# A change to a kernel

A Trainium2 kernel in raw Bass. Each change is traced through the code before it is run; then its result is given, and at the end why.

## The inputs

From the reference program:

~~~python
D_MODEL = 2048
BATCH = 1
SEQ = 256
DEPTH = 1
N_MIXERS = 2
GM_WIDTH = D_MODEL
GM_GROUPS = 8
GM_GROUP_DIM = GM_WIDTH // GM_GROUPS
GM_CHUNK = 128
NSA_HEAD_DIM = 128
NSA_HEADS = D_MODEL // NSA_HEAD_DIM
NSA_KV_HEADS = 4
NSA_GQA = NSA_HEADS // NSA_KV_HEADS
CMP_LEN = 32
CMP_STRIDE = 16
SEL_BLK = 64
SEL_TOPN = 16
SEL_LOCAL = 2
WINDOW = 512
Q_BLK = 128
FORCE = 1.0e4
NSA_Q_DIM = NSA_HEADS * NSA_HEAD_DIM
NSA_KV_DIM = NSA_KV_HEADS * NSA_HEAD_DIM
NSA_IN_DIM = NSA_Q_DIM + 6 * NSA_KV_DIM + 3 * NSA_HEADS
N_GROUPS = 4
EXP_PER_GROUP = 8
N_EXPERTS = N_GROUPS * EXP_PER_GROUP
TOP_K = 2
D_EXPERT = 512
MOE_BLK = 256
EPS = 1e-6
NEG = -1e30
kernel_name = "hybrid_gmlp_nsa_hmoe"
_drawn_inputs = setup_inputs
def setup_inputs(seed: int = 0) -> dict:
    key = jax.random.key(seed)
    keys = list(jax.random.split(key, 32))
    def nrm(shape, scale):
        return jax.random.normal(keys.pop(), shape, jnp.float32) * scale
    n_a = (DEPTH + N_MIXERS - 1) // N_MIXERS
    n_b = DEPTH // N_MIXERS
    Dh = NSA_HEAD_DIM
    return {
        "x": nrm((BATCH, SEQ, D_MODEL), 1.0),
        "norm_mix": 1.0 + nrm((DEPTH, D_MODEL), 0.02),
        "norm_ffn": 1.0 + nrm((DEPTH, D_MODEL), 0.02),
        "norm_final": 1.0 + nrm((D_MODEL,), 0.02),
        "a_w_in": nrm((n_a, D_MODEL, 2 * GM_WIDTH), D_MODEL ** -0.5),
        "a_ln_g": 1.0 + nrm((n_a, GM_WIDTH), 0.02),
        "a_ln_b": nrm((n_a, GM_WIDTH), 0.02),
        "a_w_s": nrm((n_a, GM_GROUPS, GM_CHUNK, GM_CHUNK), GM_CHUNK ** -0.5),
        "a_b_s": 1.0 + nrm((n_a, GM_GROUPS, GM_CHUNK), 0.02),
        "a_w_out": nrm((n_a, GM_WIDTH, D_MODEL), GM_WIDTH ** -0.5),
        "b_w_in": nrm((n_b, D_MODEL, NSA_IN_DIM), D_MODEL ** -0.5),
        "b_ck_pe": nrm((n_b, CMP_LEN, Dh), 0.1),
        "b_ck_w1": nrm((n_b, CMP_LEN * Dh, Dh), (CMP_LEN * Dh) ** -0.5),
        "b_ck_w2": nrm((n_b, Dh, Dh), Dh ** -0.5),
        "b_cv_pe": nrm((n_b, CMP_LEN, Dh), 0.1),
        "b_cv_w1": nrm((n_b, CMP_LEN * Dh, Dh), (CMP_LEN * Dh) ** -0.5),
        "b_cv_w2": nrm((n_b, Dh, Dh), Dh ** -0.5),
        "b_w_out": nrm((n_b, NSA_Q_DIM, D_MODEL), NSA_Q_DIM ** -0.5),
        "r_w_group": nrm((DEPTH, D_MODEL, N_GROUPS), D_MODEL ** -0.5),
        "r_b_group": nrm((DEPTH, N_GROUPS), 0.01),
        "r_w_exp": nrm((DEPTH, D_MODEL, N_EXPERTS), D_MODEL ** -0.5),
        "r_b_exp": nrm((DEPTH, N_EXPERTS), 0.01),
        "e_w_gate": nrm((DEPTH, N_EXPERTS, D_MODEL, D_EXPERT), D_MODEL ** -0.5),
        "e_w_up": nrm((DEPTH, N_EXPERTS, D_MODEL, D_EXPERT), D_MODEL ** -0.5),
        "e_w_down": nrm((DEPTH, N_EXPERTS, D_EXPERT, D_MODEL), D_EXPERT ** -0.5),
    }
def setup_inputs(seed=0):
    import zlib
    import numpy as np
    out = dict(_drawn_inputs(seed))
    spreads = {}
    factors = {'norm_final': 7.455,
     'a_ln_g': 20.812,
     'a_ln_b': 18.211,
     'a_b_s': 10.853,
     'r_b_group': 20.909,
     'r_b_exp': 16.46,
     'norm_ffn': 6.285}
    for name, (base, spread) in spreads.items():
        noise = np.random.default_rng([zlib.crc32(name.encode()), seed]).standard_normal(out[name].shape)
        drawn = base * np.exp(spread * noise) if base else spread * noise
        out[name] = jnp.asarray(drawn.astype(out[name].dtype))
    for name, factor in factors.items():
        out[name] = (out[name] * factor).astype(out[name].dtype)
    return out
~~~

## The kernel

This version passes the check below. Parts that the changes do not touch are left out, as marked.

~~~python
from contextlib import ExitStack
import concourse.bass as bass
from concourse import mybir
F32 = mybir.dt.float32
F32R = mybir.dt.float32r
I32 = mybir.dt.int32
U32 = mybir.dt.uint32
BF16 = mybir.dt.bfloat16
ALU = mybir.AluOpType
ACT = mybir.ActivationFunctionType
AX_X = mybir.AxisListType.X
P = 128
EPS = 1e-6
CAP = 32
BIG = 1.0e30
def hybrid_layer(nc, x, norm_mix, norm_ffn, norm_final, w_in, ln_g, ln_b, w_s, b_s, w_out,
                 r_w_group, r_b_group, r_w_exp, r_b_exp, e_gate, e_up, e_down, out):
    _, T, D = x.shape
    NT = T // P
    KD = D // P
    NBLK = 512
    NB = D // NBLK
# ... lines 23 to 25 left out
    NEXP = r_w_exp.shape[2]
# ... lines 27 to 30 left out
    KC = 4
    HC = 8
    NQ = P // CAP
    MAXP = T // CAP
    NCH = 6
# ... lines 36 to 38 left out
    LOOP, LAST_LOOP = 4, 30
# ... lines 40 to 48 left out
    with ExitStack() as ctx:
        def sem(name):
            return ctx.enter_context(nc.semaphore(name))
        def sb(name, shape, dt=F32, stack=ctx):
            return stack.enter_context(nc.sbuf_tensor(name, shape, dt))
# ... lines 54 to 56 left out
        ident = sb("ident", [P, P])
        before = sb("before", [P, P], BF16)
# ... lines 59 to 64 left out
        xeT = part(512, 1024, "p (k j c) -> p k j c", k=KC, j=NQ)
# ... lines 66 to 70 left out
        scatT = part(1920, 2432, "p (a t m) -> p a t m", a=2, t=NT)
        y_sb = part(2432, 2944)
# ... lines 73 to 75 left out
        h_T = part(1920, 2944, "p (k t) -> p k t", k=KC)
# ... lines 77 to 82 left out
        g_mix, g_ffn, bias_s = cols_T[:, 0:KD], cols_T[:, KD:2 * KD], cols_T[:, 2 * KD:2 * KD + GRP]
        g_rows = sb("g_rows", [P, KD])
        v_stats = sb("v_stats", [P, NT, NB, 6])
        v_mean_var = sb("v_mean_var", [P, NT, 2])
# ... lines 87 to 93 stand in the diff
        rank_of = sb("rank_of", [P, NT, NEXP])
        weight_of = sb("weight_of", [P, NT, NEXP])
        count_f = sb("count_f", [P, NEXP])
# ... lines 97 to 104 left out
        rstd_h, rms_h, ssq_h, rstd_o, rms_o, ssq_o = (rows[:, i, :] for i in range(5, 11))
# ... lines 106 to 108 left out
        iota_pass = sb("iota_pass", [P, CAP])
        top = sb("top", [P, NT, 10])
        top_at = sb("top_at", [P, 2, NT, 8], U32)
        with ExitStack() as mixer:
# ... lines 113 to 117 left out
            w_raw = sb("w_raw", [P, 4, 2, NBLK], F32, mixer)
            xT_second = sb("xT_second", [P, 2, KD // 2, T], F32R, mixer)
            w_hi = sb("w_hi", [P, 2, 2, NBLK], F32R, mixer)
            w_lo = sb("w_lo", [P, 2, 2, NBLK], F32R, mixer)
        high_slots = sb("high_slots", [P, 5 * 4096])
        slot += [high_slots[:, i * 4096:(i + 1) * 4096] for i in range(5)]
        acc = sb("acc", [P, NT, D])
        g_final = slot[1][:, 0:D]
        out_square = slot[2]
        g_ln, b_ln = slot[3][:, 0:D], slot[3][:, D:2 * D]
# ... lines 128 to 130 left out
        def xhi(k, n=1):
            return xT_part(0, k, n)
        def xlo(k, n=1):
# ... lines 134 to 149 stand in the diff
        chunk_in = [sem(f"chunk_in{s}") for s in range(NSLOT + 1)]
        wide_in = [[sem(f"wide_in{i}_{w}") for w in range(2)] for i in range(2)]
        last_in = sem("last_in")
        cols_in, cols_ps, cols_done, g_rows_in = sem("cols_in"), sem("cols_ps"), sem("cols_done"), sem("g_rows_in")
        ws_in, router_in, ln_in, final_in = sem("ws_in"), sem("router_in"), sem("ln_in"), sem("final_in")
# ... lines 155 to 172 left out
        xeT_ps, xeT_ready, scat_ps, scatT_ready = sem("xeT_ps"), sem("xeT_ready"), sem("scat_ps"), sem("scatT_ready")
        gu_half, gu_ps, gu_ready, tr_ps = sem("gu_half"), sem("gu_ps"), sem("gu_ready"), sem("tr_ps")
        silu_ready, hT_ready = sem("silu_ready"), sem("hT_ready")
        y_half, y_ps, y_ready = sem("y_half"), sem("y_ps"), sem("y_ready")
        scattered, acc_done = sem("scattered"), sem("acc_done")
        z_first, sel_first, gu_quarter = sem("z_first"), sem("sel_first"), sem("gu_quarter")
        first_part = [sem(f"first_part{i}") for i in range(2)]
        x_sel, x_xe_ps, x_xe, x_xeT_ps, x_xeT = sem("x_sel"), sem("x_xe_ps"), sem("x_xe"), sem("x_xeT_ps"), sem("x_xeT")
        x_scat_ps, x_scatT, x_in_piece, x_used = sem("x_scat_ps"), sem("x_scatT"), sem("x_in_piece"), sem("x_used")
        x_gu, x_tr_ps, x_silu, x_hT, x_y = sem("x_gu"), sem("x_tr_ps"), sem("x_silu"), sem("x_hT"), sem("x_y")
        x_scattered, x_add, x_iota = sem("x_scattered"), sem("x_add"), sem("x_iota")
# ... lines 184 to 192 stand in the diff
            return w_out[0, hc * 2 * P:(hc + 1) * 2 * P, col:col + NBLK].rearrange("(j p) n -> p j n", p=P)
        def expert_chunk(i):
            e, c = i // NCH, i % NCH
# ... lines 196 to 210 left out
        def is_wide(i):
            return LOOP <= i // NCH < LAST_LOOP and i % NCH < 4
        def wide_tile(e, w):
            s = WIDE_SLOTS[e % 2][w]
            both = low_slots[:, s * 4096:(s + 2) * 4096] if s < 5 else high_slots[:, (s - 5) * 4096:(s - 3) * 4096]
            return both.rearrange("p (k n) -> p k n", k=KD)
        earlier = [[j for j in range(i) if buffer_of(j) == buffer_of(i) and not is_wide(j)] for i in range(NCHUNK)]
        def chunk_at(i):
            return buffer_of(i), len(earlier[i])
        def chunk_tile(i):
            where = (slot + [acc[:, :, :].rearrange("p t d -> p (t d)")])[chunk_at(i)[0]]
            return where[:, :].rearrange("p (k n) -> p k n", k=8 if i % NCH < 4 else 2)
# ... lines 223 to 236 left out
        LAST_ADDS = NT * (NEXP - 1)
# ... lines 238 to 240 left out
        def _(sp):
            def load_half(src, n, hc, fresh=False):
                if not fresh:
                    sp.wait_ge(lo_done, HC * n + hc - 3)
                sp.dma_start(w_raw[:, hc % 4, :, :], src).then_inc(raw_in[hc % 4], 16)
            def load_chunk(i):
                sp.dma_start(chunk_tile(i), expert_chunk(i)).then_inc(chunk_in[chunk_at(i)[0]], 16)
            def load_x(lo, hi, landed):
                sp.dma_start(h[:, :, lo:hi], x[0, :, lo:hi].rearrange("(t p) d -> p t d", p=P)).then_inc(landed, 16)
# ... lines 250 to 257 left out
            for n in range(2 * NB):
# ... lines 259 to 263 left out
                if n == NB + 2:
                    sp.wait_ge(ln_done, NT * NB)
# ... lines 266 to 268 left out
            for n in range(NB):
                for hc in range(HC):
                    load_half(w_out_half(n * NBLK, hc), 2 * NB + n, hc)
                if n == 0:
                    sp.wait_ge(yt_ps, KD // 2)
# ... lines 274 to 276 left out
            sp.wait_ge(w_used, 3 * NB * HC - HC // 2)
            load_chunk(7)
            sp.wait_ge(lo_done, 3 * NB * HC)
            load_chunk(8)
            sp.wait_ge(w_used, 3 * NB * HC)
            load_chunk(9)
            load_chunk(10)
            sp.wait_ge(gu_quarter, 1)
# ... lines 285 to 288 left out
            sp.wait_ge(gu_half, 1)
# ... lines 290 to 293 left out
            def load_when_free(i):
                e, c = divmod(earlier[i][-1], NCH)
                sp.wait_ge((gu_half, gu_half, gu_ps, gu_ps, y_half, y_ps)[c], e + 1)
                load_chunk(i)
            def load_wide(e, w):
                sp.dma_start(wide_tile(e, w), (e_gate, e_up)[w][0, e].rearrange("(p k) n -> p k n", k=KD)
                             ).then_inc(wide_in[e % 2][w], 16)
            for i in range(IN_ACC + 4, NCH * LOOP):
                load_when_free(i)
            for e in range(LOOP, LAST_LOOP):
                sp.wait_ge(gu_ps, e - 1)
                if e == LOOP + 1:
                    sp.wait_ge(gu_half, LOOP)
                load_wide(e, 0)
                if e == LOOP:
                    sp.wait_ge(gu_ps, LOOP)
                if e == LOOP + 1:
                    sp.wait_ge(y_ps, LOOP)
                load_wide(e, 1)
                load_when_free(NCH * e + 4)
                load_when_free(NCH * e + 5)
            for e in range(LAST_LOOP, NEXP):
                sp.wait_ge(gu_ps, e - 1)
                for c in range(4):
                    load_chunk(NCH * e + c)
                sp.wait_ge(y_half, e)
                load_chunk(NCH * e + 4)
                sp.wait_ge(y_ps, e)
                i = NCH * e + 5
                if e < NEXP - 1:
                    load_chunk(i)
                else:
                    for b in range(2):
                        sp.dma_start(chunk_tile(i)[:, b, :], expert_chunk(i)[:, b, :]
# ... lines 328 to 339 stand in the diff
            pool.memset(eps_col[:, :], EPS).then_inc(consts, 1)
            pool.wait_ge(ones_ready, 1)
            pool.affine_select(out=ident[:, :], in_=ones[:, :], compare_op=ALU.is_equal, fill=0.0, base=0,
# ... lines 343 to 362 left out
            pool.tensor_tensor(w_router[:, :, :], w_router[:, :, :], g_ffn.unsqueeze(2).to_broadcast([P, KD, NR]),
                               ALU.mult).then_inc(router_w_ready, 1)
# ... lines 365 to 368 left out
            pool.tensor_tensor(w2, w1, e21, ALU.mult).then_inc(w2_done, 1)
            pool.tensor_tensor(hot1, hot1, w1.unsqueeze(2).to_broadcast([P, NT, NEXP]), ALU.mult).then_inc(w2_done, 1)
            pool.wait_ge(w2_done, 2)
            pool.tensor_tensor(hot2, hot2, w2.unsqueeze(2).to_broadcast([P, NT, NEXP]), ALU.mult).then_inc(w2_done, 1)
            pool.wait_ge(w2_done, 3)
            pool.tensor_tensor(weight_of[:, :, :], hot1, hot2, ALU.add).then_inc(weights_ready, 1)
# ... lines 375 to 382 left out
            for p in range(1, MAXP):
                then_step(pool.tensor_scalar(above, count_f[:, :], float(CAP * p), None, ALU.is_gt))
                then_step(pool.tensor_tensor(n_x, n_x, above, ALU.add))
            then_step(pool.tensor_copy(run[0], n_x))
            shift, a = 1, 0
            while shift < NEXP:
                then_step(pool.tensor_copy(run[1 - a], run[a]))
                then_step(pool.tensor_tensor(run[1 - a][:, shift:NEXP], run[a][:, shift:NEXP],
                                             run[a][:, 0:NEXP - shift], ALU.add))
# ... lines 392 to 402 stand in the diff
            act.dma_start(col_rows[0:KD, :], norm_mix.rearrange("a (k p) -> (a k) p", p=P)).then_inc(cols_in, 16)
            act.dma_start(col_rows[KD:2 * KD, :], norm_ffn.rearrange("a (k p) -> (a k) p", p=P)).then_inc(cols_in, 16)
            act.dma_start(col_rows[2 * KD:2 * KD + GRP, :], b_s[0]).then_inc(cols_in, 16)
            def hi_half(n, hc, fresh=False):
# ... lines 407 to 409 left out
                act.copy(w_hi[:, hc % 2, :, :], w_raw[:, hc % 4, :, :]).then_inc(hi_done, 1)
            def gelu_block(n, parity, dst, done):
                act.wait_ge(w_used, HC * (n + 1))
                for t in range(NT):
                    act.activation(dst(t), Z[parity][t][:, :], ACT.Gelu_apprx_tanh,
                                   scale=rstd_x[:, t:t + 1]).then_inc(done, 1)
            def square_x(t):
                act.activation(v[:, t, :], h[:, t, :], ACT.Square, accum_out=ssq_x[:, t:t + 1]).then_inc(sumsq_x_done, 1)
            def x_hi(k):
                act.wait_ge(xt_ps, k + 1)
                act.activation(xhi(k), X[k % 4][:, 0:T], ACT.Copy, scale=g_mix[:, k:k + 1]).then_inc(xt_hi, 1)
            act.wait_ge(cols_ps, 1)
            act.copy(cols_T[:, :], Z[0][0][:, 0:2 * KD + GRP]).then_inc(cols_done, 1)
            act.wait_ge(cols_done, 1)
            for j in range(2):
                x_hi(j)
                act.wait_ge(raw_in[0], 16)
                act.copy(w_hi[:, 0, j, :], w_raw[:, 0, j, :]).then_inc((hi_first, hi_done)[j], 1)
# ... lines 428 to 439 left out
            act.activation(rms_x, ssq_x, ACT.Sqrt, scale=1.0 / D, bias=eps_col[:, :]).then_inc(rms_x_done, 1)
# ... lines 441 to 461 left out
            for hc in range(2, HC):
                hi_half(n, hc)
                if hc == 2:
                    act.wait_ge(var_done, NT)
                    act.activation(std_v, v_mean_var[:, :, 1], ACT.Sqrt, bias=eps_col[:, :]).then_inc(std_done, 1)
# ... lines 467 to 506 left out
            def sumsq_h_of(t, b):
                act.wait_ge(h_done, NT * b + t + 1)
                act.activation(square[t], h[:, t, b * NBLK:(b + 1) * NBLK], ACT.Square,
                               accum_out=sumsq_h[:, t, b:b + 1]).then_inc(sumsq_h_done, 1)
# ... lines 511 to 513 left out
            def hT_first(b):
                act.wait_ge(ht_ps, 2 * b + 1)
                act.copy(h_T[:, 0:2, :], X[0][:, :].rearrange("p (k t) -> p k t", k=2)).then_inc(ht_act, 1)
# ... lines 517 to 526 left out
            act.copy(h_T[:, :, 0:P], X[0][:, :].rearrange("p (k t) -> p k t", k=KC)).then_inc(ht_act, 1)
            sumsq_h_of(1, NB - 1)
            act.wait_ge(ssq_h_done, 1)
            act.activation(rms_h, ssq_h, ACT.Sqrt, scale=1.0 / D, bias=eps_col[:, :]).then_inc(rms_h_done, 1)
# ... lines 531 to 535 left out
            def copy_xe(e):
# ... lines 537 to 539 left out
                act.copy(xe, XE[:, :]).then_inc(xe_ready, 1)
            def copy_scatT(e):
                act.wait_ge(scat_ps, e + 1)
                if e > 1:
                    act.wait_ge(scattered, NT * (e - 1))
                act.copy(scatT[:, e % 2, :, :], XE[:, 0:NT * P].rearrange("p (a t) -> p a t", a=NT)).then_inc(scatT_ready, 1)
            def copy_gu(e):
                act.wait_ge(gu_ps, e + 1)
                act.copy(gu, GU[:, 0:256]).then_inc(gu_ready, 1)
            def gate_silu(e):
                act.wait_ge(tr_ps, e + 1)
                act.activation(silu_g[:, :, :], TRG.rearrange("p (b c) -> p b c", b=2)[:, :, 0:2 * CAP], ACT.Silu
                               ).then_inc(silu_ready, 1)
            def copy_y(e):
# ... lines 554 to 560 stand in the diff
                    copy_xe(e + 1)
                gate_silu(e)
                if e == NEXP - 1:
                    act.activation(unused[:, 3:4], eps_col[:, :], ACT.Sqrt)
# ... lines 565 to 569 left out
            def extra_pass(i):
                e = act.value_load(pass_e_i[0:1, bass.ds(i, 1)], min_val=0, max_val=NEXP - 1)
                act.wait_ge(x_xe_ps, i + 1)
                act.copy(xe, XE[:, :]).then_inc(x_xe, 1)
                act.wait_ge(x_scat_ps, i + 1)
                act.copy(scatT[:, 0, :, :], XE[:, 0:NT * P].rearrange("p (a t) -> p a t", a=NT)).then_inc(x_scatT, 1)
                for k in range(KD):
                    for g in range(2):
                        act.wait_ge(x_used, XUSED * i + 2 * k + g + 1)
                        src = (e_gate, e_up)[g][0, e, :, :]
# ... lines 580 to 582 left out
                act.copy(gu, GU[:, 0:256]).then_inc(x_gu, 1)
# ... lines 584 to 586 left out
                for m in range(FT * NB):
                    f, j = m // NB, m % NB
                    act.wait_ge(x_used, XUSED * i + 2 * KD + m + 1)
                    src = e_down[0, e, (f // 2) * 256:(f // 2 + 1) * 256, j * NBLK:(j + 1) * NBLK]
                    act.dma_start(x_piece, src.rearrange("(p b) n -> p b n", b=2)[:, f % 2, :]).then_inc(x_in_piece, 16)
                act.wait_ge(x_used, XUSED * i + XUSED + 1)
                act.copy(y_sb, Y[:, :]).then_inc(x_y, 1)
            def restore():
                act.wait_ge(r_xe_ps, 1)
                act.copy(xe, XE[:, :]).then_inc(r_xe, 1)
                act.wait_ge(r_scat_ps, 1)
                act.copy(scatT[:, BREAK % 2, :, :], XE[:, 0:NT * P].rearrange("p (a t) -> p a t", a=NT)
                         ).then_inc(r_scatT, 1)
            copy_xe(0)
            copy_scatT(0)
            for e in range(BREAK):
                expert(e)
# ... lines 604 to 628 stand in the diff
            def lo_half(n, hc):
                dve.wait_ge(hi_done, HC * n + hc + 1)
                dve.tensor_tensor(w_lo[:, hc % 2, :, :], w_raw[:, hc % 4, :, :],
                                  w_hi[:, hc % 2, :, :].bitcast(F32), ALU.subtract).then_inc(lo_done, 1)
            def x_lo(k):
                dve.wait_ge(xt_hi, k + 1)
                dve.scalar_tensor_tensor(out=xlo(k), in0=X[k % 4][:, 0:T], scalar=g_mix[:, k:k + 1],
                                         in1=xhi(k).bitcast(F32), op0=ALU.mult, op1=ALU.subtract).then_inc(xt_lo, 1)
# ... lines 637 to 665 left out
            for t in range(NT):
                dve.bn_aggr(v_mean_var[:, t, :], v_stats[:, t, :, :].rearrange("p a b -> p (a b)")).then_inc(var_done, 1)
# ... lines 668 to 673 left out
            def norm_v(i):
                t, b = i % NT, i // NT
                cols = slice(b * NBLK, (b + 1) * NBLK)
                dve.scalar_tensor_tensor(out=v[:, t, cols], in0=v[:, t, cols], scalar=v_mean_var[:, t, 0:1],
                                         in1=g_ln[:, cols], op0=ALU.subtract, op1=ALU.mult).then_inc(ln_step, 1)
                dve.wait_ge(ln_step, NT * NB + 2 + i)
                dve.scalar_tensor_tensor(out=v[:, t, cols], in0=v[:, t, cols], scalar=rstd_v[:, t:t + 1],
                                         in1=b_ln[:, cols], op0=ALU.mult, op1=ALU.add).then_inc(ln_done, 1)
# ... lines 682 to 685 left out
            def gate_v(b):
                for t in range(NT):
                    dve.wait_ge(u_ready, NT * b + t + 1)
                    dve.wait_ge(sv_done, NT * (b + 1))
                    cols = slice(b * NBLK, (b + 1) * NBLK)
                    dve.tensor_tensor(v[:, t, cols], u[:, b % 2, t, :], v[:, t, cols], ALU.mult).then_inc(y_done, 1)
# ... lines 692 to 720 left out
            def add_x(b):
                dve.wait_ge(w_used, HC * (2 * NB + b + 1))
                for t in range(NT):
                    cols = slice(b * NBLK, (b + 1) * NBLK)
                    dve.tensor_tensor(h[:, t, cols], Z[b % 2][t][:, :], h[:, t, cols], ALU.add).then_inc(h_done, 1)
# ... lines 726 to 733 left out
            for t in range(NT):
                cols = slice((NB - 1) * NBLK, NB * NBLK)
# ... lines 736 to 739 left out
                dve.tensor_tensor(h[:, t, cols], Z[(NB - 1) % 2][t][:, :], h[:, t, cols], ALU.add).then_inc(h_done, 1)
            dve.wait_ge(ht_ps, 2 * NB)
            dve.tensor_copy(h_T[:, :, P:2 * P], X[1][:, :].rearrange("p (k t) -> p k t", k=KC)).then_inc(ht_dve, 1)
            dve.wait_ge(sumsq_h_done, NT * NB)
            dve.tensor_reduce(ssq_h, sumsq_h[:, :, :], AX_X, ALU.add).then_inc(ssq_h_done, 1)
# ... lines 745 to 778 left out
            for i, (hot, values) in enumerate(((hot1, masked), (hot2, masked2))):
# ... lines 780 to 786 left out
                if i == 0:
                    for t in range(NT):
                        dve.scalar_tensor_tensor(out=masked2[:, t, :], in0=hot1[:, t, :], scalar=-2 * BIG,
                                                 in1=masked[:, t, :], op0=ALU.mult, op1=ALU.add).then_inc(r_step, 1)
            dve.tensor_tensor(mask[:, :, :], hot1, hot2, ALU.add).then_inc(mask_done, 1)
            dve.wait_ge(mask_done, 1)
            dve.tensor_scalar(off, mask[:, :, :], -1000.0, 1000.0, ALU.mult, ALU.add).then_inc(r_step, 1)
# ... lines 794 to 828 left out
            g_of = g_rows[:, :].rearrange("p (b k) -> p k b", k=KC).unsqueeze(3).to_broadcast([P, KC, NQ, CAP])
            def scale_xeT(e):
                dve.wait_ge(xeT_ps, e + 1)
                dve.tensor_tensor(xeT[:, :, :, :], TRX[:, :].rearrange("p (b j c) -> p b j c", b=KC, j=NQ), g_of,
                                  ALU.mult).then_inc(xeT_ready, 1)
            def make_hT(e):
                dve.wait_ge(silu_ready, e + 1)
                dve.tensor_tensor(hT[:, :, :], silu_g[:, :, :],
                                  TRG.rearrange("p (b c) -> p b c", b=2)[:, :, 2 * CAP:4 * CAP], ALU.mult
                                  ).then_inc(hT_ready, 1)
            def add_out(e, t):
                dve.wait_ge(scattered, NT * e + t + 1)
                dve.tensor_tensor(acc[:, t, :], OUT[:, :], (acc if e else h)[:, t, :], ALU.add).then_inc(acc_done, 1)
# ... lines 842 to 853 stand in the diff
                then_step(dve.tensor_tensor(pass_cmp, iota_cap[:, 0:MAXX].unsqueeze(2).to_broadcast([P, MAXX, NEXP]),
                                            run, ALU.is_ge))
                then_step(dve.tensor_reduce(pass_t[:, :], pass_cmp, AX_X, ALU.add))
                then_step(dve.tensor_copy(pass_e_i[:, :], pass_t[:, :]))
                then_step(dve.tensor_tensor(pass_cmp, pass_cmp, rx[:, 0, :].unsqueeze(1).to_broadcast([P, MAXX, NEXP]),
                                            ALU.mult))
                then_step(dve.tensor_reduce(pass_t[:, :], pass_cmp, AX_X, ALU.add))
                then_step(dve.tensor_tensor(pass_t[:, :], iota_cap[:, 0:MAXX], pass_t[:, :], ALU.subtract))
                dve.tensor_scalar(pass_rank[:, :], pass_t[:, :], float(CAP), float(CAP), ALU.mult, ALU.add
                                  ).then_inc(passes_ready, 1)
                dve.wait_ge(passes_ready, 1)
            def flush():
                list_passes()
                for t in range(NT):
                    dve.wait_ge(f_scattered, t + 1)
                    dve.tensor_tensor(acc[:, t, :], OUT[:, :], acc[:, t, :], ALU.add).then_inc(f_add, 1)
            def restore():
                dve.memset(y_sb, 0.0).then_inc(r_y, 1)
# ... lines 872 to 878 left out
                dve.tensor_tensor(xeT[:, :, :, :], TRX[:, :].rearrange("p (b j c) -> p b j c", b=KC, j=NQ), g_of,
                                  ALU.mult).then_inc(r_xeT, 1)
# ... lines 881 to 887 left out
            def extra_pass(i):
# ... lines 889 to 901 left out
                dve.tensor_tensor(xeT[:, :, :, :], TRX[:, :].rearrange("p (b j c) -> p b j c", b=KC, j=NQ), g_of,
                                  ALU.mult).then_inc(x_xeT, 1)
                dve.wait_ge(x_silu, i + 1)
                dve.tensor_tensor(hT[:, :, :], silu_g[:, :, :],
                                  TRG.rearrange("p (b c) -> p b c", b=2)[:, :, 2 * CAP:4 * CAP], ALU.mult
                                  ).then_inc(x_hT, 1)
                for t in range(NT):
                    dve.wait_ge(x_scattered, NT * i + t + 1)
                    dve.tensor_tensor(acc[:, t, :], OUT[:, :], acc[:, t, :], ALU.add).then_inc(x_add, 1)
# ... lines 911 to 913 left out
            choose(1)
            for e in range(BREAK):
                expert(e)
# ... lines 917 to 941 stand in the diff
            for _ in range(WARM):
                pe.matmul(Z[1][0][:, 0:P], ones[:, :], ones[:, :], start=True, stop=True)
            pe.wait_ge(consts, IDENT_READY)
            pe.wait_ge(cols_in, 16 * 3)
            pe.transpose(Z[0][0][:, 0:2 * KD + GRP], col_rows[:, :], ident[0:2 * KD + GRP, 0:2 * KD + GRP]
                         ).then_inc(cols_ps, 1)
            def transpose_x(k):
                pe.wait_ge(x_first if k < 2 else x_in[k * P // NBLK], 16)
                if k >= 4:
                    pe.wait_ge(xt_lo, k - 3)
                for t in range(NT):
                    ins = pe.transpose(X[k % 4][:, t * P:(t + 1) * P], h[:, t, k * P:(k + 1) * P], ident[:, :])
# ... lines 954 to 1064 left out
            for b in range(NB):
# ... lines 1066 to 1076 left out
                column_block(2 * NB + b, b % 2, (lambda k: pe.wait_ge(yt_lo, k // 2 + 1)) if b == 0 else None, midway,
                             last=(b == NB - 1))
# ... lines 1079 to 1105 left out
            def gather(e, m=0):
                if e == 0:
                    pe.wait_ge(sel_first, 1)
                else:
                    pe.wait_ge(sel_ready, 2 * m + (e + 1))
                    pe.wait_ge(scatT_ready, 2 * m + e)
                for t in range(NT):
                    if e == 0 and t == 1:
                        pe.wait_ge(sel_ready, 1)
                    for j in range(NB):
                        ins = pe.matmul(XE[j * CAP:(j + 1) * CAP, :], sel[:, e % 2, t, :], gather_columns(t, j),
                                        start=(t == 0), stop=(t == NT - 1))
                ins.then_inc(xe_ps, 1)
            def transpose_xe(e, m=0):
                pe.wait_ge(xe_ready, 2 * m + (e + 1))
                if e:
                    pe.wait_ge(xeT_ready, 2 * m + e)
                for b in range(KC):
                    ins = pe.transpose(TRX[:, b * P:(b + 1) * P], xe.rearrange("p (c k) -> p k c", k=KC)[:, b, :],
                                       ident[:, :])
                ins.then_inc(xeT_ps, 1)
                pe.wait_ge(scat_ready, 2 * m + (e + 1))
                for t in range(NT):
                    ins = pe.transpose(XE[:, t * P:(t + 1) * P], scat[:, t, :, :].rearrange("p q c -> p (q c)"), ident[:, :])
                ins.then_inc(scat_ps, 1)
            def wait_chunk(i, m=0):
                s, before_it = chunk_at(i)
                per_turn = 16 if i % NCH < 4 else 32
# ... lines 1134 to 1160 stand in the diff
                    ins = pe.transpose(TRG[:, b * P:(b + 1) * P], gu.rearrange("p (c b) -> p b c", b=2)[:, b, :],
                                       ident[:, :])
                ins.then_inc(tr_ps, 1)
            def down(e, m=0):
                pe.wait_ge(hT_ready, 2 * m + (e + 1))
                if e:
                    pe.wait_ge(y_ready, 2 * m + e)
                for c in range(2):
                    i = NCH * e + 4 + c
# ... lines 1170 to 1175 stand in the diff
                                            chunk_tile(i)[:, b, j * NBLK:(j + 1) * NBLK],
                                            start=(c == 0 and b == 0), stop=(c == 1 and b == 1))
                    ins.then_inc((y_half, y_ps)[c], 1)
            def scatter(e, t, m=0):
                if t == 0:
                    pe.wait_ge(y_ready, 2 * m + (e + 1))
                    pe.wait_ge(scatT_ready, 2 * m + (e + 1))
                if NT * e + t:
                    pe.wait_ge(acc_done, 2 * NT * m + (NT * e + t))
                for j in range(NB):
# ... lines 1186 to 1213 stand in the diff
                pe.wait_ge(y_ready, BREAK)
                pe.wait_ge(xeT_ready, BREAK + 1)
                pe.wait_ge(scatT_ready, BREAK + 1)
                for t in range(NT):
                    if t == 0:
                        pe.wait_ge(acc_done, NT * (BREAK - 1))
                    else:
                        pe.wait_ge(f_add, t)
                    for j in range(NB):
                        rows_j = slice(j * CAP, (j + 1) * CAP)
                        ins = pe.matmul(O[j], scatT[rows_j, (BREAK - 1) % 2, t, :], y_sb[rows_j, :], start=True, stop=True)
# ... lines 1225 to 1248 left out
            def extra_pass(i):
# ... lines 1250 to 1278 left out
                for m in range(FT * NB):
                    f, j = m // NB, m % NB
                    pe.wait_ge(x_in_piece, XIN * i + 16 * (2 * KD + m + 1))
                    pe.matmul(Y[j * CAP:(j + 1) * CAP, :], hT[:, f % 2, (f // 2) * CAP:(f // 2 + 1) * CAP],
# ... lines 1283 to 1285 left out
                for t in range(NT):
                    pe.wait_ge(x_add, NT * i + t + 1)
                    for j in range(NB):
                        rows_j = slice(j * CAP, (j + 1) * CAP)
                        ins = pe.matmul(O[j], scatT[rows_j, 0, t, :], y_sb[rows_j, :], start=True, stop=True)
                    ins.then_inc(x_scattered, 1)
            pe.sem_inc(x_used, 1)
            gather(0)
            transpose_xe(0)
            for e in range(BREAK):
# ... lines 1296 to 1304 stand in the diff
    import numpy as _np
    import concourse.bacc as _bacc
    from concourse.bass_utils import run_bass_kernel_spmd as _run
    nc = _bacc.Bacc("TRN2", target_bir_lowering=False, num_devices=1)
    arrays, args = {}, []
    for name in _INS:
        a = _np.ascontiguousarray(inputs[name])
        arrays[f"in_{name}"] = a
        args.append(nc.dram_tensor(f"in_{name}", a.shape, mybir.dt.from_np(a.dtype), kind="ExternalInput").ap())
    out = nc.dram_tensor("out_h", inputs["x"].shape, F32, kind="ExternalOutput").ap()
# ... lines 1315 to 1317 left out
~~~

## The check

Each version is built for the chip and then run in the instruction-level simulator with its race detector on. The run must end, and the outputs must be finite and agree with the reference within bounds. A version can fail by a data race, a semaphore race, a deadlock, NaN or inf, wrong values, a read of memory that it has not written, or a refusal by the build. The simulator fills memory that was never written with NaN and refuses most reads of bytes that still belong to an earlier tile.

## Change 1, to the kernel above

~~~diff
--- before.py
+++ after.py
@@ -87,7 +87,8 @@
         rows = sb("rows", [P, 12, NT])
         unused = sb("unused", [P, 4])
         sumsq_h = sb("sumsq_h", [P, NT, NB])
-        sumsq_o = sb("sumsq_o", [P, NT, NB])
+        sumsq_o = sb("sumsq_o", [P, NT, 3])
+        o_stats, o_mean_var = v_stats[:, :, 0:2, :], v_mean_var
         eps_col = sb("eps_col", [P, 1])
         iota_e = sb("iota_e", [P, NT, NEXP])
         mask = sb("mask", [P, NT, NEXP], BF16)
@@ -134,16 +135,19 @@
             return xT_part(1, k, n)
         OUT = ctx.enter_context(nc.psum_tensor("scattered_out", [P, NB * NBLK], F32))
         bank = [OUT[:, i * NBLK:(i + 1) * NBLK] for i in range(4)]
-        bank += [ctx.enter_context(nc.psum_tensor(f"bank{i}", [P, NBLK], F32)) for i in range(4, 8)]
+        PAIR = ctx.enter_context(nc.psum_tensor("pair", [P, 2 * NBLK], F32))
+        bank += [PAIR[:, i * NBLK:(i + 1) * NBLK] for i in range(2)]
+        bank += [ctx.enter_context(nc.psum_tensor(f"bank{i}", [P, NBLK], F32)) for i in range(6, 8)]
         Z = [[bank[0], bank[1]], [bank[2], bank[3]]]
         X = bank[4:8]
         L = bank[6:8]
         R = bank[7]
         COUNTS = slice(128, 128 + NEXP)
         O = bank[0:4]
-        XE, GU, TRX, Y = bank[4], bank[5], bank[6], bank[7]
+        XE, TRX, GU, Y = bank[4], bank[5], bank[6], bank[7]
         TRG = GU[:, 256:512]
-        O_LAST = [XE, GU, TRX, Y]
+        FINAL = [[XE, TRX, O[0], O[1]], [O[2], O[3], GU, Y]]
+        FINAL_PAIR = [PAIR[:, :], OUT[:, 2 * NBLK:4 * NBLK]]
         x_in = [sem(f"x_in{q}") for q in range(NB)]
         x_first, hi_first, lo_first, ones_ready = sem("x_first"), sem("hi_first"), sem("lo_first"), sem("ones_ready")
         raw_in = [sem(f"raw_in{s}") for s in range(4)]
@@ -184,9 +188,11 @@
         f_scattered, f_add = sem("f_scattered"), sem("f_add")
         r_sel, r_xe_ps, r_xe, r_xeT_ps, r_xeT = sem("r_sel"), sem("r_xe_ps"), sem("r_xe"), sem("r_xeT_ps"), sem("r_xeT")
         r_scat_ps, r_scatT, r_y, r_next = sem("r_scat_ps"), sem("r_scatT"), sem("r_y"), sem("r_next")
-        acc_g_done, out_ready_act = sem("acc_g_done"), sem("out_ready_act")
-        ssq_o_done, ssq_o_sum, rms_o_done, rstd_o_done, out_ready, out_stored = (
-            sem("ssq_o_done"), sem("ssq_o_sum"), sem("rms_o_done"), sem("rstd_o_done"), sem("out_ready"), sem("out_stored"))
+        y_last_act, y_last_dve, final_ps = sem("y_last_act"), sem("y_last_dve"), sem("final_ps")
+        scaled_act, out_ready, out_ready_pool = sem("scaled_act"), sem("out_ready"), sem("out_ready_pool")
+        ssq_act, part_act, o_step, part_dve, rms_o_done, rstd_o_done, out_stored = (
+            sem("ssq_act"), sem("part_act"), sem("o_step"), sem("part_dve"), sem("rms_o_done"), sem("rstd_o_done"),
+            sem("out_stored"))
         def w_in_half(col, hc):
             return w_in[0, hc * 2 * P:(hc + 1) * 2 * P, bass.ds(col, NBLK)].rearrange("(j p) n -> p j n", p=P)
         def w_out_half(col, hc):
@@ -328,12 +334,21 @@
                                      ).then_inc((chunk_in[chunk_at(i)[0]], last_in)[b], 16)
             sp.wait_ge(gu_ps, NEXP - 1)
             sp.dma_start(g_final, norm_final.rearrange("(a d) -> a d", a=1).partition_broadcast(P)).then_inc(final_in, 16)
-            for t in range(NT):
-                for j in range(2):
-                    sp.wait_ge((out_ready, out_ready_act)[j], t + 1)
-                    cols = slice(j * D // 2, (j + 1) * D // 2)
-                    sp.dma_start(out[0, t * P:(t + 1) * P, cols], acc[:, t, cols]).then_inc(out_stored, 16)
-            sp.wait_ge(out_stored, 16 * NT * 2)
+            def store_blocks(t, j, n):
+                cols = slice(j * NBLK, (j + n) * NBLK)
+                sp.dma_start(out[0, t * P:(t + 1) * P, cols], acc[:, t, cols]).then_inc(out_stored, 16)
+            sp.wait_ge(out_ready, 1)
+            store_blocks(0, 0, 2)
+            sp.wait_ge(out_ready, 2)
+            sp.wait_ge(out_ready_pool, 1)
+            store_blocks(0, 2, 2)
+            sp.wait_ge(out_ready, 3)
+            store_blocks(1, 0, 2)
+            sp.wait_ge(out_ready, 4)
+            store_blocks(1, 2, 1)
+            sp.wait_ge(out_ready_pool, 2)
+            store_blocks(1, 3, 1)
+            sp.wait_ge(out_stored, 16 * 5)
         @block.gpsimd
         def _(pool):
             pool.memset(ones[:, :], 1.0).then_inc(ones_ready, 1)
@@ -392,11 +407,10 @@
                 shift, a = 2 * shift, 1 - a
             pool.tensor_copy(n_extra_i[:, :], run[a][:, NEXP - 1:NEXP]).then_inc(extra_ready, 1)
             pool.wait_ge(final_in, 16)
+            last = slice((NB - 1) * NBLK, D)
             for t in range(NT):
-                for j in range(NB):
-                    cols = slice(j * NBLK, (j + 1) * NBLK)
-                    pool.wait_ge(acc_done, LAST_ADDS + NB * t + j + 1)
-                    pool.tensor_tensor(h[:, t, cols], acc[:, t, cols], g_final[:, cols], ALU.mult).then_inc(acc_g_done, 1)
+                pool.wait_ge(scaled_act, t + 1)
+                pool.tensor_tensor(acc[:, t, last], h[:, t, last], g_final[:, last], ALU.mult).then_inc(out_ready_pool, 1)
         IDENT_READY, ALL_CONSTS = 2, 6
         @block.scalar
         def _(act):
@@ -554,7 +568,10 @@
                 act.wait_ge(y_ps, e + 1)
                 if e:
                     act.wait_ge(scattered, NT * e)
-                act.copy(y_sb, Y[:, :]).then_inc(y_ready, 1)
+                if e < NEXP - 1:
+                    act.copy(y_sb, Y[:, :]).then_inc(y_ready, 1)
+                else:
+                    act.copy(y_sb[:, 0:NBLK // 2], Y[:, 0:NBLK // 2]).then_inc(y_last_act, 1)
             def expert(e):
                 copy_gu(e)
                 if e + 1 < NEXP:
@@ -604,25 +621,37 @@
             extra_passes(act, flush, extra_pass, restore)
             for e in range(BREAK, NEXP):
                 expert(e)
-            def square_out(t, j):
-                act.wait_ge(acc_done, LAST_ADDS + NB * t + j + 1)
-                act.activation(out_square[:, t * D + j * NBLK:t * D + (j + 1) * NBLK], acc[:, t, j * NBLK:(j + 1) * NBLK],
-                               ACT.Square, accum_out=sumsq_o[:, t, j:j + 1]).then_inc(ssq_o_done, 1)
-            def scale_out(t):
-                act.wait_ge(ssq_o_sum, t + 1)
-                act.activation(rms_o[:, t:t + 1], ssq_o[:, t:t + 1], ACT.Sqrt, scale=1.0 / D,
-                               bias=eps_col[:, :]).then_inc(rms_o_done, 1)
+            def square_pair(t):
+                act.wait_ge(final_ps, NB * t + 2)
+                act.activation(out_square[:, 0:2 * NBLK], FINAL_PAIR[t], ACT.Square, accum_out=sumsq_o[:, t, 0:1]
+                               ).then_inc(ssq_act, 1)
+            def part_of_mean(t, i, src, bias):
+                act.activation(sumsq_o[:, t, i:i + 1], src, ACT.Identity, scale=1.0 / D, bias=bias).then_inc(part_act, 1)
+            def root_out(t, dve_blocks, other):
+                act.wait_ge(part_dve, t + 1)
+                act.activation(rms_o[:, t:t + 1], ssq_o[:, t:t + 1], ACT.Sqrt, scale=dve_blocks * NBLK / D, bias=other
+                               ).then_inc(rms_o_done, 1)
+            def scale_last(t):
                 act.wait_ge(rstd_o_done, t + 1)
-                act.wait_ge(acc_g_done, NB * (t + 1))
-                act.activation(acc[:, t, D // 2:D], h[:, t, D // 2:D], ACT.Copy, scale=rstd_o[:, t:t + 1]
-                               ).then_inc(out_ready_act, 1)
-            for j in range(NB):
-                square_out(0, j)
-            square_out(1, 0)
-            scale_out(0)
-            for j in range(1, NB):
-                square_out(1, j)
-            scale_out(1)
+                act.activation(h[:, t, (NB - 1) * NBLK:D], FINAL[t][NB - 1][:, :], ACT.Copy, scale=rstd_o[:, t:t + 1]
+                               ).then_inc(scaled_act, 1)
+            square_pair(0)
+            act.wait_ge(ssq_act, 1)
+            part_of_mean(0, 1, sumsq_o[:, 0, 0:1], eps_col[:, :])
+            act.wait_ge(part_act, 1)
+            root_out(0, 2, sumsq_o[:, 0, 1:2])
+            square_pair(1)
+            act.wait_ge(ssq_act, 2)
+            part_of_mean(1, 1, sumsq_o[:, 1, 0:1], eps_col[:, :])
+            act.wait_ge(final_ps, NB + 3)
+            act.activation(out_square[:, 0:NBLK], FINAL[1][2][:, :], ACT.Square, accum_out=sumsq_o[:, 0, 2:3]).then_inc(ssq_act, 1)
+            scale_last(0)
+            act.wait_ge(ssq_act, 3)
+            act.wait_ge(part_act, 2)
+            part_of_mean(1, 2, sumsq_o[:, 0, 2:3], sumsq_o[:, 1, 1:2])
+            act.wait_ge(part_act, 3)
+            root_out(1, 1, sumsq_o[:, 1, 2:3])
+            scale_last(1)
         @block.vector
         def _(dve):
             dve.sem_inc(x_add, 1)
@@ -842,12 +871,14 @@
             def expert(e):
                 if e > 0:
                     add_out(e - 1, 0)
+                if e == NEXP - 1:
+                    add_out(e - 1, 1)
                 make_hT(e)
                 if e + 1 < NEXP:
                     scale_xeT(e + 1)
                 if e + 2 < NEXP:
                     choose(e + 2)
-                if e > 0:
+                if 0 < e < NEXP - 1:
                     add_out(e - 1, 1)
             def list_passes():
                 run = rx[:, RUN, :].unsqueeze(1).to_broadcast([P, MAXX, NEXP])
@@ -917,25 +948,36 @@
             extra_passes(dve, flush, extra_pass, restore)
             for e in range(BREAK, NEXP):
                 expert(e)
-            def last_add(t, j):
-                dve.wait_ge(scattered, NT * (NEXP - 1) + NB * t + j + 1)
-                cols = slice(j * NBLK, (j + 1) * NBLK)
-                dve.tensor_tensor(acc[:, t, cols], (O, O_LAST)[t][j][:, :], acc[:, t, cols], ALU.add).then_inc(acc_done, 1)
-            def scale_out(t):
-                dve.wait_ge(ssq_o_done, NB * (t + 1))
-                dve.tensor_reduce(ssq_o[:, t:t + 1], sumsq_o[:, t, :], AX_X, ALU.add).then_inc(ssq_o_sum, 1)
+            dve.wait_ge(y_ps, NEXP)
+            dve.wait_ge(scattered, LAST_ADDS)
+            dve.tensor_copy(y_sb[:, NBLK // 2:NBLK], Y[:, NBLK // 2:NBLK]).then_inc(y_last_dve, 1)
+            def part_of_mean(t, blocks):
+                for i, j in enumerate(blocks):
+                    dve.wait_ge(final_ps, NB * t + j + 1)
+                    dve.bn_stats(o_stats[:, t, i, :], FINAL[t][j][:, :]).then_inc(o_step, 1)
+                dve.wait_ge(o_step, (2, 4)[t])
+                dve.bn_aggr(o_mean_var[:, t, :], o_stats[:, t, 0:len(blocks), :].rearrange("p a b -> p (a b)")
+                            ).then_inc(o_step, 1)
+                dve.wait_ge(o_step, (3, 5)[t])
+                dve.scalar_tensor_tensor(out=ssq_o[:, t:t + 1], in0=o_mean_var[:, t, 0:1], scalar=o_mean_var[:, t, 0:1],
+                                         in1=o_mean_var[:, t, 1:2], op0=ALU.mult, op1=ALU.add).then_inc(part_dve, 1)
+            def rstd_out(t):
                 dve.wait_ge(rms_o_done, t + 1)
                 dve.reciprocal(rstd_o[:, t:t + 1], rms_o[:, t:t + 1]).then_inc(rstd_o_done, 1)
                 dve.wait_ge(rstd_o_done, t + 1)
-                dve.wait_ge(acc_g_done, NB * (t + 1))
-                dve.tensor_scalar(acc[:, t, 0:D // 2], h[:, t, 0:D // 2], rstd_o[:, t:t + 1], None, ALU.mult
-                                  ).then_inc(out_ready, 1)
-            for j in range(NB):
-                last_add(0, j)
-            for j in range(NB):
-                last_add(1, j)
-            scale_out(0)
-            scale_out(1)
+            def scale_blocks(t, j, src):
+                cols = slice(j * NBLK, j * NBLK + src.shape[1])
+                dve.scalar_tensor_tensor(out=acc[:, t, cols], in0=src, scalar=rstd_o[:, t:t + 1],
+                                         in1=g_final[:, cols], op0=ALU.mult, op1=ALU.mult).then_inc(out_ready, 1)
+            part_of_mean(0, (2, 3))
+            rstd_out(0)
+            dve.wait_ge(final_in, 16)
+            scale_blocks(0, 0, FINAL_PAIR[0])
+            scale_blocks(0, 2, FINAL[0][2][:, :])
+            part_of_mean(1, (NB - 1,))
+            rstd_out(1)
+            scale_blocks(1, 0, FINAL_PAIR[1])
+            scale_blocks(1, 2, FINAL[1][2][:, :])
         @block.tensor
         def _(pe):
             pe.wait_ge(ones_ready, 1)
@@ -1134,27 +1176,30 @@
                 pe.wait_ge(chunk_in[s], per_turn * m + 16 * (before_it + 1))
                 if i in (IN_ACC + 2, IN_ACC + 3):
                     pe.wait_ge(first_part[i - IN_ACC - 2], 16)
+            def gate_up_half(e, a, m=0):
+                if a == 0:
+                    pe.wait_ge(xeT_ready, 2 * m + (e + 1))
+                    if e:
+                        pe.wait_ge(hT_ready, 2 * m + e)
+                if is_wide(NCH * e):
+                    tiles = [wide_tile(e, w)[:, 8 * a:8 * (a + 1), :] for w in range(2)]
+                    for w in range(2 if a == 0 else 0):
+                        pe.wait_ge(wide_in[e % 2][w], 16 * m + 16 * ((e - LOOP) // 2 + 1))
+                else:
+                    tiles = [chunk_tile(NCH * e + 2 * a), chunk_tile(NCH * e + 2 * a + 1)]
+                    wait_chunk(NCH * e + 2 * a, m)
+                    wait_chunk(NCH * e + 2 * a + 1, m)
+                for k in range(8):
+                    for c in range(NQ):
+                        ins = pe.matmul(GU[c * CAP:(c + 1) * CAP, 0:256], xeT[:, k % KC, 2 * a + k // KC, :],
+                                        tiles[c // 2][:, k, (c % 2) * 256:(c % 2 + 1) * 256],
+                                        start=(a == 0 and k == 0), stop=(a == 1 and k == 7))
+                    if e == 0 and a == 0 and k == 3:
+                        ins.then_inc(gu_quarter, 1)
+                ins.then_inc((gu_half, gu_ps)[a], 1)
             def gate_up(e, m=0):
-                pe.wait_ge(xeT_ready, 2 * m + (e + 1))
-                if e:
-                    pe.wait_ge(hT_ready, 2 * m + e)
                 for a in range(2):
-                    if is_wide(NCH * e):
-                        tiles = [wide_tile(e, w)[:, 8 * a:8 * (a + 1), :] for w in range(2)]
-                        for w in range(2 if a == 0 else 0):
-                            pe.wait_ge(wide_in[e % 2][w], 16 * m + 16 * ((e - LOOP) // 2 + 1))
-                    else:
-                        tiles = [chunk_tile(NCH * e + 2 * a), chunk_tile(NCH * e + 2 * a + 1)]
-                        wait_chunk(NCH * e + 2 * a, m)
-                        wait_chunk(NCH * e + 2 * a + 1, m)
-                    for k in range(8):
-                        for c in range(NQ):
-                            ins = pe.matmul(GU[c * CAP:(c + 1) * CAP, 0:256], xeT[:, k % KC, 2 * a + k // KC, :],
-                                            tiles[c // 2][:, k, (c % 2) * 256:(c % 2 + 1) * 256],
-                                            start=(a == 0 and k == 0), stop=(a == 1 and k == 7))
-                        if e == 0 and a == 0 and k == 3:
-                            ins.then_inc(gu_quarter, 1)
-                    ins.then_inc((gu_half, gu_ps)[a], 1)
+                    gate_up_half(e, a, m)
             def transpose_gu(e, m=0):
                 pe.wait_ge(gu_ready, 2 * m + (e + 1))
                 for b in range(2):
@@ -1170,6 +1215,7 @@
                     wait_chunk(i, m)
                     for b in range(2):
                         if i == NCHUNK - 1 and b == 1:
+                            put_acc(1, 2)
                             pe.wait_ge(last_in, 16)
                         for j in range(NB):
                             ins = pe.matmul(Y[j * CAP:(j + 1) * CAP, :], hT[:, b, c * CAP:(c + 1) * CAP],
@@ -1186,28 +1232,46 @@
                     rows_j = slice(j * CAP, (j + 1) * CAP)
                     ins = pe.matmul(O[j], scatT[rows_j, e % 2, t, :], y_sb[rows_j, :], start=True, stop=True)
                 ins.then_inc(scattered, 1)
-            def last_scatter(e):
-                pe.wait_ge(y_ready, e + 1)
-                pe.wait_ge(scatT_ready, e + 1)
+            def put_acc(t, j):
+                pe.matmul(FINAL[t][j][:, :], ident[:, :], acc[:, t, j * NBLK:(j + 1) * NBLK], start=True, stop=False)
+            def last_scatter(t, j):
+                rows_j = slice(j * CAP, (j + 1) * CAP)
+                pe.matmul(FINAL[t][j][:, :], scatT[rows_j, (NEXP - 1) % 2, t, :], y_sb[rows_j, :], start=False, stop=True
+                          ).then_inc(final_ps, 1)
+            def last_expert():
+                e = NEXP - 1
+                scatter(e - 1, 0)
+                scatter(e - 1, 1)
+                pe.wait_ge(scatT_ready, NEXP)
+                pe.wait_ge(xeT_ready, NEXP)
+                put_acc(0, 0)
+                put_acc(0, 1)
+                gate_up_half(e, 0)
                 pe.wait_ge(acc_done, LAST_ADDS)
-                for t in range(NT):
-                    for j in range(NB):
-                        rows_j = slice(j * CAP, (j + 1) * CAP)
-                        pe.matmul((O, O_LAST)[t][j][:, :], scatT[rows_j, e % 2, t, :], y_sb[rows_j, :],
-                                  start=True, stop=True).then_inc(scattered, 1)
+                for t, j in ((0, 2), (0, 3), (1, 0), (1, 1)):
+                    put_acc(t, j)
+                gate_up_half(e, 1)
+                transpose_gu(e)
+                down(e)
+                pe.wait_ge(y_last_act, 1)
+                pe.wait_ge(y_last_dve, 1)
+                for j in range(NB):
+                    last_scatter(0, j)
+                for j in range(NB - 1):
+                    last_scatter(1, j)
+                put_acc(1, NB - 1)
+                last_scatter(1, NB - 1)
             def expert(e, m=0):
                 gate_up(e, m)
                 if e > 0:
                     scatter(e - 1, 0, m)
-                if e + 1 < NEXP:
-                    gather(e + 1, m)
+                gather(e + 1, m)
                 transpose_gu(e, m)
-                if e + 1 < NEXP:
-                    transpose_xe(e + 1, m)
-                if e == NEXP - 1:
+                transpose_xe(e + 1, m)
+                if e == NEXP - 2:
                     scatter(e - 1, 1, m)
                 down(e, m)
-                if 0 < e < NEXP - 1:
+                if 0 < e < NEXP - 2:
                     scatter(e - 1, 1, m)
             def flush():
                 pe.wait_ge(passes_ready, 1)
@@ -1296,9 +1360,9 @@
                 expert(e)
             extra_passes(pe, flush, extra_pass, restore)
             looped_experts()
-            for e in range(LAST_LOOP, NEXP):
+            for e in range(LAST_LOOP, NEXP - 1):
                 expert(e)
-            last_scatter(NEXP - 1)
+            last_expert()
 _INS = ["x", "norm_mix", "norm_ffn", "norm_final", "a_w_in", "a_ln_g", "a_ln_b", "a_w_s", "a_b_s", "a_w_out",
         "r_w_group", "r_b_group", "r_w_exp", "r_b_exp", "e_w_gate", "e_w_up", "e_w_down"]
 def kernel(**inputs):
~~~

### Trace

1. The diff, hunk by hunk.
- `sumsq_o` becomes [P, NT, 3]; `o_stats` and `o_mean_var` alias `v_stats` and `v_mean_var`.
- PSUM: `PAIR` covers banks 4 and 5. XE=4, TRX=5, GU=6, Y=7. `FINAL[0]` = banks 4, 5, 0, 1 and `FINAL[1]` = banks 2, 3, 6, 7.
- New semaphores: `y_last_act`, `y_last_dve`, `final_ps`, `scaled_act`, `out_ready_pool`, `ssq_act`, `part_act`, `o_step`, `part_dve`.
- SP: five stores out of `acc`.
- Pool: `acc[:, t, last] = h * g_final` after `scaled_act`.
- ACT `copy_y`: for e=31 it copies `Y[:, 0:256]` only.
- ACT tail: squares, roots and scaling read `FINAL` in PSUM.
- DVE `expert`: `add_out(30, 1)` moves ahead of `make_hT(31)`.
- DVE tail: copy of `Y[:, 256:512]`, `bn_stats`, scaling from PSUM.
- PE: `gate_up` split in halves; `put_acc(1, 2)` inside `down`; new `last_expert`; `expert` conditions move to `NEXP - 2`.

2. Constants: NT=2, NB=4, NBLK=512, NEXP=32, CAP=32, LAST_ADDS=62. PSUM holds 4 + 2 + 1 + 1 = 8 banks, the same total as before. `put_acc` is an fp32 matmul of SBUF `ident` by a 512-column slice of SBUF `acc`, with one bank of output, so the operands are legal. The Pool instruction touches SBUF only. `scale_blocks` has one PSUM tensor input.

3. The PE's scatters at the end. The loop now runs `expert(30)` only. It calls `scatter(29, 0)`. Since `e == NEXP - 2`, it calls `scatter(29, 1)` before `down`, and skips the later call. `scattered` is then 60. `last_expert` issues `scatter(30, 0)`, which waits `y_ready >= 31` and `acc_done >= 60`, then `scatter(30, 1)`, which waits `acc_done >= 61`. `scattered` ends at 62.
Does DVE reach these counts? In `expert(30)` it does `add_out(29, 0)` (59), `make_hT(30)`, `scale_xeT(31)` and `add_out(29, 1)` (60). In `expert(31)` it does `add_out(30, 0)` (waits `scattered >= 61`, gives 61) and `add_out(30, 1)` (waits 62, gives 62). `make_hT(30)` needs only `transpose_gu(30)` and the ACT silu, both ahead of `down(30)`. No cycle forms here.

4. `put_acc(0, 0)` and `put_acc(0, 1)` read `acc[:, 0, 0:1024]` and write banks 4 and 5.
- The last writer of `acc[:, 0, :]` is `add_out(30, 0)`, covered by the `acc_done >= 61` wait in `scatter(30, 1)`.
- Bank 4's last reader is `copy_scatT(31)`, covered by `pe.wait_ge(scatT_ready, NEXP)`.
- Bank 5's last reader is `scale_xeT(31)`, covered by `pe.wait_ge(xeT_ready, NEXP)`.
The next four `put_acc` calls write banks 0 to 3 after `pe.wait_ge(acc_done, LAST_ADDS)`, when both DVE reads of `OUT` are complete. These accesses are ordered.

5. `put_acc(1, 2)` writes all of bank 6 (GU and TRG) at `i == NCHUNK - 1`, `b == 1` in `down(31)`. Could a reader still be there? `copy_gu(31)` is behind `gu_ready`, waited on in `transpose_gu`. `gate_silu(31)` precedes `make_hT(31)` through `silu_ready`. `down` opens with `pe.wait_ge(hT_ready, ... e + 1)` = 32. All readers are done. Its `start=True` clears bits in bank 6 only, so the open group in Y (bank 7) keeps adding.

6. The split copy of Y for e=31. On ACT:
`act.wait_ge(y_ps, e + 1)` (32), `act.wait_ge(scattered, NT * e)` (62), then `act.copy(y_sb[:, 0:NBLK // 2], Y[:, 0:NBLK // 2])`.
On DVE:
`dve.wait_ge(y_ps, NEXP)` (32), `dve.wait_ge(scattered, LAST_ADDS)` (62), then `dve.tensor_copy(y_sb[:, NBLK // 2:NBLK], Y[:, NBLK // 2:NBLK])`.
`Y` is `bank7`, [128, 512] fp32, one 2 KiB bank. Both reads span all 128 partitions, so all four quadrants. Does anything order the two?
- `scattered` stood at 62 long before (step 3), so both are released by the same increment, the last matmul of `down(31)` raising `y_ps` to 32.
- The DVE instruction before the copy is `make_hT(31)`, since `scale_xeT`, `choose` and the second `add_out` are skipped at e=31. It waits on `silu_ready`, which ACT raises before `copy_y`, so it says nothing about the ACT copy.
- `y_last_act` and `y_last_dve` are waited on only by the PE. Neither engine waits for the other's.
- The call of `copy_y` inside ACT's `expert` is in lines left out; `copy_y` itself is printed whole and holds no such wait.
The Trainium skill, "PSUM — Partial Sum Buffer", states that two different engines on one bank and quadrant at once collide, a ScalarE read against a VectorE read included, even on disjoint columns, and that PSUM must be guarded by bank and not by address. The two halves of bank 7 are read with no order between them: a PSUM bank conflict.

7. After the copies. The PE waits for both semaphores before `last_scatter`, so `y_sb` is whole. `put_acc(1, 3)` overwrites bank 7 only after both reads. `final_ps` counts 1 to 4 for t=0 and 5 to 8 for t=1. Successive `last_scatter` calls use different row tiles, but each goes to its own bank. Each adds with `start=False` onto bits set by its `put_acc`, and no later `start=True` touches those banks.

8. Tail for t=0. ACT `square_pair(0)` reads banks 4 and 5 after `final_ps >= 2`. DVE `bn_stats` reads banks 0 and 1 after 3 and 4. `o_step` runs 1, 2, then 3 from `bn_aggr`, matching the waits (2, 3). DVE's `scale_blocks(0, 0)` on banks 4 and 5 follows `rms_o_done >= 1`, which follows `ssq_act >= 1`. ACT `scale_last(0)` reads bank 1 after `rstd_o_done`, later than the `bn_stats` on it, while DVE reads banks 4, 5 and 0. The banks are disjoint at every point.

9. Tail for t=1. ACT reads banks 2 and 3 (`final_ps >= 6`) and bank 6 (`>= 7`). DVE `bn_stats` reads bank 7 (`>= 8`), with `o_step` 4 and 5. DVE's scaling of banks 2, 3 and 6 follows `rms_o_done >= 2`, which follows `ssq_act >= 3`. `scale_last(1)` on bank 7 follows `rstd_o_done >= 2`. One gap remains: the third Square rewrites `out_square[:, 0:NBLK]`, and `ssq_act >= 2` precedes it, which closes that as well.

10. Arithmetic. For t=0, `ssq_o` = mean² + var over 1024 columns, scaled by 1024/2048, plus (sum of squares of 1024 columns)/2048 + eps. For t=1, the scale is 512/2048, and the bias is sum(block 2)/D + sum(pair)/D + eps. Both give the mean square. `sumsq_o[:, 0, 2]` is written by the third Square before it is read under `ssq_act >= 3`.

11. Stores. `out_ready` 1 to 4 and `out_ready_pool` 1 and 2 cover the columns each store reads. Writes to `acc[:, t, :]` come after `final_ps` values later than the `put_acc` reads of them. Five DMAs give 80 on `out_stored`.

12. Weighing. Steps 3 to 5 and 7 to 11 close on printed waits, and no deadlock or wrong sum appears. Step 6 does not close: the ACT and DVE reads of bank 7 have no semaphore between them on any schedule, and both start on `y_ps` reaching 32. The forecast is that the run stops there, at the last expert's copy of `Y`, with a PSUM bank conflict.

Verdict before the run: it fails with a data race (chance of passing: 10 in 100).

### Result

The version failed with a data race.

~~~text
PsumBankConflict: PSUM bank conflict (core 0): DVE READ(bank7) and the earlier Activation READ(bank7) both use PSUM bank 7, partitions 0-31, and nothing orders them: the earlier instruction is Activation instruction #344 and engine DVE is only synchronized with Activation instructions through #342.
Prior Instruction I-1818 : ACT TensorCopy wait:S[scattered]>=62 out=[dt.float32@arena_set+2432:[[2944, 128], [1, 256]]] in=[dt.float32@bank7_set:[[512, 128], [1, 256]]]  update:S[y_last_act]++1
Current Instruction I-2816 : DVE TensorCopy wait:S[scattered]>=62 out=[dt.float32@arena_set+2688:[[2944, 128], [1, 256]]] in=[dt.float32@bank7_set+256:[[512, 128], [1, 256]]]  update:S[y_last_dve]++1
~~~

## Trying a fix

Step 6 found this fault: I-1818 (ACT) and I-2816 (DVE) read bank 7, and DVE knows Activation only through #342, not #344. A repair must order the two reads; `y_last_act` already marks the first one's end, so DVE can wait on it.

~~~diff
--- before.py
+++ after.py
@@ -951,4 +951,5 @@
             dve.wait_ge(y_ps, NEXP)
             dve.wait_ge(scattered, LAST_ADDS)
+            dve.wait_ge(y_last_act, 1)
             dve.tensor_copy(y_sb[:, NBLK // 2:NBLK], Y[:, NBLK // 2:NBLK]).then_inc(y_last_dve, 1)
             def part_of_mean(t, blocks):
~~~

The increment of `y_last_act` rides on the ACT copy itself, so DVE's read of bank 7 starts after that read completes. ACT's copy needs `y_ps` and `scattered`, neither of which depends on the later DVE copy, so no cycle arises. The PE's wait on the same semaphore is unaffected. The split copy stays, with its halves in turn. The remaining risk is an ordering fault or wrong sum in the tail, which this stop hid; steps 7 to 11 hold. Chance of passing: 88 in 100.

The patched version passed the check.

The run confirms that one wait for the ScalarE copy removes the conflict and that no fault behind it stops the check; the patched version was not run on a chip. It cures the fault and gives up only the overlap of the two half copies. The cause's "A repair must order the two reads" is too strong: one engine could copy all of `Y` instead. The other hunks passed together; none is proven alone.

## Why change 1 failed

The rule is in the Trainium skill, "PSUM — Partial Sum Buffer": guard by bank and quadrant, between two reading engines too. Before the change, ScalarE alone copied `Y` out, and VectorE's read in `last_add` came after TensorE's `y_ready` wait.

A chip would likely be harmed too (not run): the skill reports a collision error and mostly wrong data for colliding readers, and one `y_ps` increment releases both copies.

The trace in hindsight. Step 6 decided it, and it holds. Step 1 is wrong in one detail: the roots do not read `FINAL` in PSUM, since `root_out` reads `ssq_o` and a column of `sumsq_o`, both in SBUF.

Step 6 met left-out lines at the call of `copy_y`; the message settles that doubt, since it shows that copy and VectorE's with no order between them. Steps 3 and 4 assumed that the counts carry unchanged through `looped_experts`, which is not printed; the `scattered` wait in the message and the pass of the patched version fit that. Step 12 therefore says too much when it has these steps close on printed waits. The trace named no second fault, and the patched version's run showed none.

To carry over. When a change splits the evacuation of a PSUM tile between ScalarE and VectorE, map each part to its bank and quadrant. Column halves of one bank in the same quadrant can collide, even as two reads, unless semaphores order the two accesses, directly or through another engine.
